# A change to a kernel

A Trainium2 kernel in Tile. Each change is traced through the code before it is run; then its result is given, and at the end why.

## The inputs

From the reference program:

~~~python
D_MODEL = 1024
BATCH = 1
SEQ = 1024
DEPTH = 1
GMLP_WIDTH = 512
GMLP_GROUPS = 8
GMLP_HEAD = GMLP_WIDTH // GMLP_GROUPS
CHUNK = 128
S5_WIDTH = 256
S5_GROUP_CH = 16
S5_GROUPS = S5_WIDTH // S5_GROUP_CH
S5_STATE = 64
P_TOTAL = 2 * GMLP_WIDTH + S5_WIDTH + 2 * D_MODEL
N_EXPERTS = 16
CAPACITY_FACTOR = 2
EXPERT_FF = 2048
EPS = 1e-6
HEAD_DIM = 128
HEADS_PER_GROUP = 4
DILATION_GROUPS = ((128, 1), (512, 4), (2048, 16))
N_GROUPS = 3
ATT_WIDTH = HEADS_PER_GROUP * HEAD_DIM
QKV_WIDTH = N_GROUPS * ATT_WIDTH
BAND_BLOCK = 128
LRU_WIDTH = D_MODEL
LRU_BLOCKS = 16
LRU_BLOCK_DIM = LRU_WIDTH // LRU_BLOCKS
CONV_WIDTH = 4
LRU_C = 8.0
N_BRANCHES = 2
NORM_EPS = 1e-6
NEG_INF = -1e30
SPLIT_SIZES = (QKV_WIDTH, QKV_WIDTH, QKV_WIDTH, ATT_WIDTH, LRU_WIDTH, LRU_WIDTH, N_BRANCHES * D_MODEL)
IN_WIDTH = 3 * QKV_WIDTH + ATT_WIDTH + 2 * LRU_WIDTH + N_BRANCHES * D_MODEL
_drawn_inputs = setup_inputs
def setup_inputs(seed=0):
    out = dict(first_inputs(seed))
    for name, value in second_inputs(seed + 1).items():
        if name != "x":
            out[name + "_2"] = value
    return out
def setup_inputs(seed=0):
    import zlib
    import numpy as np
    out = dict(_drawn_inputs(seed))
    spreads = {}
    factors = {'norm1_g': 3.227,
     'b_gate': 8.0,
     'gmlp_ln_g': 6.155,
     'gmlp_ln_b': 5.856,
     's5_lam_re': 200.0,
     's5_lam_im': 24.304,
     's5_log_dt': 79.424,
     's5_b_re': 149.784,
     's5_b_im': 140.304,
     's5_c_re': 172.504,
     's5_c_im': 107.4,
     's5_b_glu': 23.855,
     'norm2_g': 4.029,
     'final_g': 2.755,
     'b_mod_2': 4.299,
     'g_pre_2': 3.155,
     'conv_b_2': 6.723,
     'b_rg_2': 64.0,
     'b_ig_2': 64.0,
     'g_post_2': 11.455}
    for name, (base, spread) in spreads.items():
        noise = np.random.default_rng([zlib.crc32(name.encode()), seed]).standard_normal(out[name].shape)
        drawn = base * np.exp(spread * noise) if base else spread * noise
        out[name] = __import__('jax').numpy.asarray(drawn.astype(out[name].dtype))
    for name, factor in factors.items():
        out[name] = (out[name] * factor).astype(out[name].dtype)
    return out
~~~

## The kernel

This version passes the check below. Parts that the changes do not touch are left out, as marked.

~~~python
import math
import numpy as np
import concourse.bass as bass
import concourse.tile as tile
from concourse import mybir
from contextlib import ExitStack
F32 = mybir.dt.float32
FR = mybir.dt.float32r
BF = mybir.dt.bfloat16
I32 = mybir.dt.int32
AF = mybir.ActivationFunctionType
OP = mybir.AluOpType
# ... lines 13 to 26 left out
SMW = _lay([("ident", 128), ("anti", 128), ("ones", 128), ("g1", 8), ("bg", 16), ("bs", 8), ("bglu", 2),
            ("lre", 16), ("lim", 16), ("ldt", 16), ("dsk", 16), ("wr", 128), ("own", 16),
# ... lines 29 to 41 left out
def prep(inp):
# ... lines 43 to 53 left out
    def put(n, v):
        c, w = SM[n]
        sm[:v.shape[0], c:c + w] = v
    put("ident", np.eye(128, dtype=f))
    put("anti", np.eye(128, dtype=f)[::-1])
    put("ones", np.ones((128, 128), f))
    put("g1", a["norm1_g"][0].reshape(8, 128).T)
    put("bg", a["b_gate"][0].reshape(16, 128).T)
    put("bs", a["gmlp_b_s"][0].T)
    put("bglu", a["s5_b_glu"][0].reshape(2, 128).T)
    sp = lambda v: v.reshape(2, 8, 128).transpose(2, 0, 1).reshape(128, 16)
    put("lre", sp(a["s5_lam_re"][0]))
    put("lim", sp(a["s5_lam_im"][0]))
    put("ldt", sp(np.repeat(a["s5_log_dt"][0][:, :, None], 64, 2)))
    put("dsk", a["s5_d"][0].T)
    put("wr", a["w_router"][0].reshape(8, 128, 16).transpose(1, 0, 2).reshape(128, 128))
    put("g2c", a["norm2_g"][0].reshape(8, 128).T)
    colv = lambda v: v.reshape(-1, 128).T
    put("cT", colv(a["c_2"][0]))
    put("bsh", colv(a["b_mod_2"][0, :1024]))
    put("bsc", colv(a["b_mod_2"][0, 1024:2048]))
    put("gpre", colv(a["g_pre_2"][0]))
    put("fgc", colv(a["final_g"]))
# ... lines 77 to 90 left out
    put("own", (ee[:, None] == np.arange(16)[None, :]).astype(f))
# ... lines 92 to 131 left out
    o["wsT"] = np.ascontiguousarray(a["gmlp_w_s"][0].transpose(2, 0, 1)).reshape(128, 1024)
# ... lines 133 to 138 left out
class K:
    def __init__(s, tc, ins, ctx):
        s.tc, s.nc, s.i, s.ctx = tc, tc.nc, ins, ctx
        s.pp = ctx.enter_context(tc.tile_pool(name="pp", bufs=8, space=PSUM))
        s.dp = ctx.enter_context(tc.tile_pool(name="dp", bufs=1, space=DRAM))
        s.base = ctx.enter_context(tc.tile_pool(name="base", bufs=1))
        s.pool = s.base
# ... lines 146 to 161 left out
    def t(s, shape, tag, bufs=1, dt=F32, pool=None):
        return (pool or s.pool).tile(shape, dt, name=s.nm(tag), tag=tag, bufs=bufs)
    def g(s, tag, bufs=1, dt=F32, pool=None):
        return s.t([128, 1024], tag, bufs, dt, pool)
    NR, NH = 4, 3
    def a(s, dt=FR):
        return s.t([128, 1024], "A", 16, dt, s.base)
    MW = (1152, 1152, 1152, 1040, 1040, 1040)
    def m(s, q, n=1024, dt=F32):
        return s.t([128, s.MW[q]], f"m{q}", 1, dt, s.base)[:, :n]
    def wraw(s, n=1024):
        return s.t([128, n], "wr", s.NR, pool=s.base)
    def wload(s, src, eng=None):
        raw = s.wraw()
        (eng or s.nc.sync).dma_start(raw, src)
        return raw
    def split(s, raw, hi=None, lo=None, eng=None):
        if hi is None:
            hi = s.g("wh", s.NH, FR, s.base)
            lo = s.g("wl", s.NH, FR, s.base)
# ... lines 182 to 226 left out
    def expm1(s, x, n, new):
        v = s.nc.vector
        xc, k, r, p, e = (new(n) for _ in range(5))
        ki = new(n).bitcast(I32)
# ... lines 231 to 250 left out
class Pair:
    OPS = dict(P1="11", P2="12", P3="s4", P4="22", P5="s1", P6="s2", P7="s3")
    def __init__(s, k, srcs, places, part, done, new=None):
        s.k, s.o, s.part, s.done, s.t = k, places, part, done, None
        s.new = new or (lambda n: k.t([128, 1024 if n == "t12" else 512], n, 2 if n == "p1" else 1))
# ... lines 256 to 258 left out
    def sums(s, eng=None):
        eng = eng or s.k.nc.vector
        s.t = s.new("t12")
# ... lines 262 to 272 left out
    def D(s):
        k = s.k
        s.d = k.g("wh", k.NH, FR, k.base), k.g("wl", k.NH, FR, k.base)
        k.split(s.raw[0][:, 512:], s.d[0][:, :512], s.d[1][:, :512])
    def product(s, p, n, w, o, start):
        for kk in range(4):
# ... lines 279 to 282 left out
    def first(s):
# ... lines 284 to 286 left out
        s.p1 = s.new("p1")
# ... lines 288 to 291 left out
    def rest(s, after):
# ... lines 293 to 295 left out
        u2 = s.new("u2")
# ... lines 297 to 300 left out
        u5 = s.new("u5")
# ... lines 302 to 312 left out
class Mod:
    def __init__(s, k):
        s.k, s.n = k, 0
        c, nc = k.c, k.nc
        s.sc = k.t([128, 8], "msc", pool=k.base)
        nc.scalar.activation(s.sc, c("cT"), AF.Sigmoid)
        nc.vector.tensor_tensor(s.sc, s.sc, c("cT"), op=OP.mult)
        k.gs, k.sh = k.t([128, 8], "mgs", pool=k.base), k.t([128, 8], "msh", pool=k.base)
        k.gpd = k.dp.tile([128, 1024], F32, name="gpd", tag="gpd")
    def step(s, tag):
        k, nc = s.k, s.k.nc
        V = nc.vector
        th, kk = s.n // 8, s.n % 8
        s.n += 1
        raw = k.wload(k.i["w_mod"][kk * 128:(kk + 1) * 128, th * 1024:(th + 1) * 1024])
        if kk == 0:
            s.acc = k.g(tag)
            V.tensor_scalar(s.acc, raw, s.sc[:, 0:1], None, op0=OP.mult)
        else:
            V.scalar_tensor_tensor(s.acc, raw, s.sc[:, kk:kk + 1], s.acc, op0=OP.mult, op1=OP.add)
        if kk < 7:
            return
        c = k.c
        ones = c("ones")
        if th < 2:
            p = k.ps("pb")
            for m in range(8):
                k.mm(p[:, m:m + 1], s.acc[:, m * 128:(m + 1) * 128], ones[:, :1], True, True)
            if th == 0:
                V.tensor_tensor(k.sh, p[:, :8], c("bsh"), op=OP.add)
            else:
                V.tensor_tensor(k.gs, p[:, :8], c("bsc"), op=OP.add)
                V.scalar_tensor_tensor(k.gs, k.gs, 1.0, c("gpre"), op0=OP.add, op1=OP.mult)
                V.tensor_tensor(k.gs, k.gs, c("fgc"), op=OP.mult)
        else:
            gp, bg = k.wraw(), k.wraw()
            for t, n in ((gp, "gpost"), (bg, "bgate2")):
                a = k.i[n]
                nc.sync.dma_start(t, bass.AP(tensor=a.tensor, offset=a.offset, ap=[[0, 128], [1, 1024]]))
            for h in range(2):
                hs = slice(h * 512, h * 512 + 512)
                p = k.ps("pb")
                k.mm(p, ones, s.acc[:, hs], True, True)
                V.tensor_tensor(bg[:, hs], p, bg[:, hs], op=OP.add)
                V.tensor_tensor(gp[:, hs], gp[:, hs], bg[:, hs], op=OP.mult)
            nc.sync.dma_start(k.gpd, gp)
def block2(k, out, dbg=None):
    nc, i, c = k.nc, k.i, k.c
    V, S, SY, GP = nc.vector, nc.scalar, nc.sync, nc.gpsimd
# ... lines 362 to 364 left out
    halves = [slice(0, 512), slice(512, 1024)]
# ... lines 366 to 368 left out
    sq = k.t([128, SQW], "sq", pool=k.base)
# ... lines 370 to 376 left out
        SY.dma_start(t, bass.AP(tensor=a.tensor, offset=a.offset, ap=[[0, 128], [1, 1024]]))
    class Spill:
        def __init__(s, dst):
            s.dst = dst
        def one(s, h, p):
            st = k.t([128, 512], "st", 2)
            S.activation(st, p, AF.Copy)
            SY.dma_start(s.dst[:, halves[h]], st)
        def two(s, h, a, b):
            st = k.t([128, 512], "st", 2)
            V.tensor_tensor(st, a, b, op=ADD)
            SY.dma_start(s.dst[:, halves[h]], st)
    class Keep:
        def __init__(s, dst):
            s.dst = dst
        def one(s, h, p):
            S.activation(s.dst[:, halves[h]], p, AF.Copy)
        def two(s, h, a, b):
            V.tensor_tensor(s.dst[:, halves[h]], a, b, op=ADD)
    class Merge:
        def __init__(s, m, q):
            s.dst, s.gate = yd[m], k.m(q)
            SY.dma_start(s.gate, mgd[8 + m])
            S.activation(s.gate, s.gate, AF.Sigmoid)
        def one(s, h, p):
            st = k.t([128, 512], "st", 2)
            V.tensor_tensor(st, p, s.gate[:, halves[h]], op=MUL)
            SY.dma_start(s.dst[:, halves[h]], st)
        def two(s, h, a, b):
            st = k.t([128, 512], "st", 2)
            V.tensor_tensor(st, a, b, op=ADD)
            V.tensor_tensor(st, st, s.gate[:, halves[h]], op=MUL)
            SY.dma_start(s.dst[:, halves[h]], st)
    hgd = [dram(f"hgd{f}") for f in range(8)]
    hsd = {n: [dram(f"h{n}d{x}") for x in range(2)] for n in ("s1", "s2", "s3", "s4")}
# ... lines 412 to 416 left out
    col = dict(q=Q0, k=K0, v=V0)
    running, pending = [], []
    def tick():
        if running and next(running[0], running) is running:
# ... lines 421 to 441 left out
    def part(n, kk, of=ops):
        sl = slice((kk % 2) * 512, (kk % 2) * 512 + 512)
        return tuple(z[kk // 2][:, sl] for z in of[n])
    def pairs(n):
# ... lines 446 to 449 left out
        return Pair(k, [src for src, _ in cols[n]], [mk for _, mk in cols[n]], lambda x, kk: part(x, kk, ops if n < NI else gops), done)
    lam = cq("lam")
    z8 = lambda: k.t([128, 8], k.nm("sp"), pool=pq)
    ax, s_, s2, pz, mx = z8(), z8(), z8(), z8(), z8()
    m8, p4 = z8(), z8()
    def softplus():
        hold(V.scalar_tensor_tensor(ax, lam, -1.0, lam, op0=MUL, op1=OP.min), 3)
        z, _ = k.expm1(ax, 8, lambda n: z8())
        V.tensor_scalar(s2, z, 2.0, None, op0=ADD)
        V.reciprocal(s2, s2)
        V.tensor_tensor(s_, z, s2, op=MUL)
        V.tensor_tensor(s2, s_, s_, op=MUL)
        V.tensor_scalar(pz, s2, 1.0 / 19, None, op0=MUL)
        for n in (17, 15, 13, 11, 9, 7, 5, 3):
            V.scalar_tensor_tensor(pz, pz, 1.0 / n, s2, op0=ADD, op1=MUL)
# ... lines 465 to 469 left out
    def lru(f, u):
# ... lines 471 to 474 left out
        ws = [tuple(k.t([128, 128], n + q, 1, FR) for q in "hl") for n in ("wrg", "wig")]
        for raw, w in zip((uc, r), ws):
# ... lines 477 to 480 left out
        for j in (1, 2, 3):
            V.scalar_tensor_tensor(uc, u[:, 3 - j:1027 - j], cw[:, j:j + 1], uc, op0=MUL, op1=ADD)
            yield
        if "uc" in dbg:
            SY.dma_start(dbg["uc"][f * 128:(f + 1) * 128, :], uc)
        yield
        uh, ul = k.split(uc, k.m(4, 1024, FR), k.m(3, 1024, FR))
        yield
        P = []
        for wh, wl in ws:
            for hs in halves:
                P.append(k.ps("pb"))
                k.mm3(P[-1], wh, wl, uh[:, hs], ul[:, hs], True, True)
            if not P[2:]:
                yield
        ig, d = k.m(3), k.m(4)
        for p, (b, o, hs) in zip(P, ((b, o, hs) for b, o in (("brg", r), ("big", ig)) for hs in halves)):
            S.activation(o[:, hs], p, AF.Sigmoid, bias=cq(b)[:, fs])
        yield
# ... lines 500 to 503 left out
        yield
        S.activation(r, r, AF.Copy, scale=0.5, bias=0.5)
        V.scalar_tensor_tensor(d, t, 1.0, r, op0=ADD, op1=MUL)
        yield
        V.scalar_tensor_tensor(r, d, -2.0, r, op0=ADD, op1=MUL)
        S.activation(t, t, AF.Sqrt)
        yield
        V.tensor_scalar(d, r, -2.0, -1.0, op0=MUL, op1=ADD)
        yield
# ... lines 513 to 515 left out
        yield
        S.activation(sg, sg, AF.Silu)
        V.tensor_tensor(uc, uc, r, op=MUL)
        yield
# ... lines 520 to 522 left out
        yield
        V.tensor_tensor(r, r, sg, op=MUL)
        SY.dma_start(hgd[f], r)
    def sums():
        lo, hi = halves
        todo = None
        for x in range(5):
            if x < 4:
# ... lines 531 to 533 left out
                yield
            if todo:
                put, g_, r_, t_ = todo
                GP.tensor_tensor(t_[:, lo], g_[:, hi], r_[:, hi], op=ADD)
                put("s1", t_[:, lo])
                GP.tensor_tensor(g_[:, hi], g_[:, lo], g_[:, hi], op=SUB)
                put("s3", g_[:, hi])
                yield
                GP.tensor_tensor(t_[:, hi], t_[:, lo], g_[:, lo], op=SUB)
                put("s2", t_[:, hi])
                GP.tensor_tensor(r_[:, lo], r_[:, lo], t_[:, hi], op=SUB)
                put("s4", r_[:, lo])
                yield
            todo = (lambda n, z, x=x: SY.dma_start(hsd[n][x // 2][:, halves[x % 2]], z)), g, r, t
# ... lines 548 to 557 left out
    class Head:
# ... lines 559 to 567 left out
        def turn_v(s):
            s.v = k.m(3)
            for h in range(2):
# ... lines 571 to 573 left out
                S.activation(s.v[:, halves[h]], p, AF.Copy)
# ... lines 575 to 628 left out
    def attention():
# ... lines 630 to 633 left out
        yield
        yield
        for x in range(len(units) + 1):
# ... lines 637 to 644 left out
            yield
# ... lines 646 to 651 left out
            yield
# ... lines 653 to 658 left out
        for j in range(4):
            R = nxt
            yield
# ... lines 662 to 670 left out
            yield
# ... lines 672 to 678 left out
            for g in range(3):
                V.tensor_tensor(o3[g], o3[g], bc(w[:, g], 2, 128), op=MUL)
                yield
            V.tensor_tensor(o3[0], o3[0], o3[1], op=ADD)
            yield
# ... lines 684 to 686 left out
            yield
            for h, hs in enumerate(halves):
# ... lines 689 to 693 left out
    xs = [k.a(F32) for _ in range(8)]
    def room(n):
        z = [k.g("S", 12, FR) if n in ("s2", "s3", "s4") else k.a() for _ in range(4)]
# ... lines 697 to 705 left out
    y, yh, yl, oh = (k.g("S", 12, dt) for dt in (F32, FR, FR, FR))
# ... lines 707 to 710 left out
    for h, hs in enumerate(halves):
        S.activation(yh[:, hs], Dn[h], AF.Copy, scale=prob)
        V.scalar_tensor_tensor(yl[:, hs], Dn[h], prob, yh[:, hs], op0=MUL, op1=SUB)
    for h, hs in enumerate(halves):
# ... lines 715 to 717 left out
    p0, p1 = pairs(0), pairs(1)
    a2 = [k.g("S", 12) for _ in range(4)]
    for tt in range(4, 8):
        SY.dma_start(xs[tt], k.acc[rows(tt), :])
    F = [k.m(q) for q in range(4)]
# ... lines 723 to 749 left out
    va, vb = (k.t([128, 8], "sq1", 2) for _ in range(2))
    zs = []
    for t4 in range(4):
        for h, hs in enumerate(halves):
# ... lines 754 to 762 left out
    p0.A(GP)
# ... lines 764 to 766 left out
    p0.sums(GP)
    p1.sums(GP)
    a11 = [F[kk][:, :512] for kk in range(4)]
    a12 = [F[kk][:, 512:1024] for kk in range(4)]
    for kk in range(8):
        dst = (a11 + a12)[kk]
# ... lines 773 to 776 left out
    p0.B()
    hold(k.parts[1], 1)
    dg = norms(vb)
    p0.first()
    room("s1")
    room("s2")
    a21 = [z[:, :512] for z in a2]
    a22 = [z[:, 512:] for z in a2]
    s1 = [k.m(4 + kk // 2)[:, :1024] if kk % 2 == 0 else None for kk in range(4)]
    s1 = [s1[kk // 2 * 2][:, (kk % 2) * 512:(kk % 2) * 512 + 512] for kk in range(4)]
    for kk in range(4):
        turned(1, kk, a21[kk], dg)
        turned(1, kk + 4, a22[kk], dg)
        V.tensor_tensor(s1[kk], a21[kk], a22[kk], op=ADD)
        V.tensor_tensor(a21[kk], a11[kk], a21[kk], op=SUB)
        V.tensor_tensor(a11[kk], s1[kk], a11[kk], op=SUB)
        split("s2", kk, a11[kk])
        GP.tensor_tensor(a12[kk], a12[kk], a11[kk], op=SUB)
    p1.first()
    p0.second()
# ... lines 797 to 799 left out
    room("s3")
    p0.C()
    p0.D()
    for n, z in (("s1", s1), ("s3", a21), ("22", a22)):
        for kk in range(4):
            split(n, kk, z[kk])
    room("s4")
    for kk in range(4):
        x = split("s4", kk, a12[kk])
# ... lines 809 to 812 left out
    def gload(n):
        raws[n] = []
        for x in range(2):
# ... lines 816 to 821 left out
            for y, hs in enumerate(halves):
                SY.dma_start(z[:, hs], hgd[(4 if n[1] == "2" else 0) + 2 * x + y][:, halves[n[0] == "2"]])
    def gput(n, then=None):
        z = [k.g("S", 12, FR) if n in ("s2", "s3", "s4") else k.a() for _ in range(4)]
# ... lines 826 to 830 left out
    def gated(js):
        for j in js:
            o, g = k.m((4 + j) % 6), k.wraw()
# ... lines 834 to 841 left out
    late = {(NI - 1, 3): lambda: gput("11", "s1"), (NI - 1, 0): lambda: gput("s2", "s3"), (NI - 1, 1): lambda: gput("12", "s4"),
            (NI - 1, 2): lambda: gput("s1", "22"), (NI - 1, 4): lambda: gput("s3"), (NI, 3): lambda: gput("s4"), (NI, 0): lambda: gput("22"),
            (NP - 2, 0): lambda: gated((0, 1)), (NP - 1, 0): lambda: osplit((0, 1)), (NP - 1, 1): lambda: gated((2, 3)),
            (NP - 1, 2): lambda: osplit((2, 3))}
    pair = [p0, p1]
    for n in range(NP):
        if n > 1:
            if n == NI - 1:
                while running:
                    tick()
                for z in ("11", "s2", "12"):
                    gload(z)
            pair[n].first()
# ... lines 855 to 859 left out
        if n + 1 < NP and n:
            pair.append(pairs(n + 1))
        def after(x):
            if x == 3:
                if n > 1:
                    pair[n].second()
                    pair[n].D()
            elif n + 1 < NP:
                if n or x:
                    (pair[n + 1].A, pair[n + 1].B, pair[n + 1].C)[x]()
# ... lines 870 to 874 left out
        pair[n].rest(after)
# ... lines 876 to 881 left out
    B = lambda dt=FR: k.g("B", 16, dt)
    def fproj(w, nk, xh, xl):
        raw = k.wraw()
        n = nk * 128
        SY.dma_start(raw[:, :n], w)
        wh, wl = k.g("wh", k.NH, FR, k.base), k.g("wl", k.NH, FR, k.base)
        k.split(raw[:, :n], wh[:, :n], wl[:, :n])
        ps = []
        for hs in halves:
            p = k.ps("pa")
            for kk in range(nk):
                cs = slice(kk * 128, kk * 128 + 128)
                k.mm3(p, wh[:, cs], wl[:, cs], xh[kk][:, hs], xl[kk][:, hs], kk == 0, kk == nk - 1)
            ps.append(p)
        return ps
    oh, ol = zip(*O)
    M, wo = [], []
    for m in range(8):
# ... lines 900 to 904 left out
        for h, hs in enumerate(halves):
# ... lines 906 to 916 left out
    for tt in range(8):
# ... lines 918 to 923 left out
        for h, hs in enumerate(halves):
# ... lines 925 to 935 left out
        for h, hs in enumerate(halves):
# ... lines 937 to 940 left out
def block1(k, dbg=None):
    nc, i = k.nc, k.i
    V, S, PE, SY, GP = nc.vector, nc.scalar, nc.tensor, nc.sync, nc.gpsimd
# ... lines 944 to 951 left out
    k.pb = PB.__enter__()
    P1 = k.tc.tile_pool(name="P1", bufs=1)
    k.pool = P1.__enter__()
    w_in, xT = i["w_in"], i["xT"]
    ws_p, xh, xl = [], [], []
    for kk in range(8):
        raw = k.wload(xT[kk * 128:(kk + 1) * 128, :])
        if kk % 4 == 0:
            ws_p.append(k.split(k.wload(w_in[4, kk // 4])))
        h, l = k.a(), k.a()
        S.activation(h, raw, AF.Copy, scale=c("g1")[:, kk:kk + 1])
        V.scalar_tensor_tensor(l, raw, c("g1")[:, kk:kk + 1], h, op0=OP.mult, op1=OP.subtract)
        xh.append(h)
        xl.append(l)
    s5raw = k.g("s5raw")
    SY.dma_start(s5raw, i["s5"])
    pv = [k.split(k.wload(w_in[2, q])) for q in range(2)]
    ps_s = [k.ps("pb") for _ in range(4)]
    for kk in range(8):
        wh, wl = ws_p[kk // 4]
        for j in range(8):
            o = ps_s[j // 2][:, (j % 2) * 256:(j % 2) * 256 + 256]
            sl = slice(j, T, 8)
            cs = slice((kk % 4) * 256, (kk % 4) * 256 + 256)
            k.mm3(o, xh[kk][:, sl], xl[kk][:, sl], wh[:, cs], wl[:, cs], kk == 0 and j % 2 == 0, kk == 7)
    vs = [k.g("U", 4, pool=k.pb) for _ in range(4)]
    def project(c0, hc, pc=None, pair=False):
        pc = pc or [k.split(k.wload(w_in[c0 // 256 + hc, q])) for q in range(2)]
        for tt in range(8):
            if not pair or tt % 2 == 0:
                p = k.ps()
            o = p[:, tt % 2 * 256:tt % 2 * 256 + 256] if pair else p[:, :256]
            for kk in range(8):
                wh, wl = pc[kk // 4]
                cs = slice((kk % 4) * 256, (kk % 4) * 256 + 256)
                sl = slice(tt * 128, tt * 128 + 128)
                k.mm3(o, xh[kk][:, sl], xl[kk][:, sl], wh[:, cs], wl[:, cs], kk == 0, kk == 7)
            yield o, tt, vs[tt // 2][:, (tt % 2) * 512 + hc * 256:(tt % 2) * 512 + hc * 256 + 256]
    ssq = k.t([128, 8], "ssq")
    xpv = i["xp"].rearrange("(c j) d -> c j d", j=8)
    for j in range(8):
        xj = k.m(j % 4)
        SY.dma_start(xj, xpv[:, j, :])
        S.activation(k.m(4 + j % 2), xj, AF.Square, accum_out=ssq[:, j:j + 1])
    V.tensor_scalar(ssq, ssq, 1.0 / D, EPS, op0=OP.mult, op1=OP.add)
    r_p = k.rsqrt(ssq, 8, "rq")
    rd = k.m(4)
    V.tensor_tensor(rd.rearrange("p (c j) -> p c j", j=8), bc(ident, 2, 8), bc(r_p, 1, 128), op=OP.mult)
    r_bc = k.g("r_bc", pool=k.pb)
    for h in range(2):
        p = k.ps("pb")
        k.mm(p, ones, rd[:, h * 512:(h + 1) * 512], start=True, stop=True)
        S.activation(r_bc[:, h * 512:(h + 1) * 512], p, AF.Copy)
    r_t = k.t([128, 8], "r_t", pool=k.pb)
    V.tensor_tensor(rd.rearrange("p (n t) -> p n t", n=8), r_bc.rearrange("p (n t) -> p n t", n=8), bc(ident, 1, 8), op=OP.mult)
    V.tensor_reduce(r_t, rd.rearrange("p (n t) -> p n t", n=8), axis=AX.X, op=OP.add)
    ss = [k.g("s", 2) for _ in range(2)]
    for j in range(8):
        for hf in range(2):
            p = ps_s[j // 2][:, (j % 2) * 256 + hf * 128:(j % 2) * 256 + hf * 128 + 128].rearrange("p (g h) -> p g h", h=16)
            S.activation(ss[hf].rearrange("p (g j h) -> p g j h", g=8, j=8)[:, :, j, :], p, AF.Copy, scale=r_p[:, j:j + 1])
    v0 = list(project(512, 0, pv, True))
    pv = [k.split(k.wload(w_in[3, q])) for q in range(2)]
    if "s" in dbg:
        for hf in range(2):
            SY.dma_start(dbg["s"][:, hf * 1024:(hf + 1) * 1024], ss[hf])
    def put_v(o, tt, d):
        S.activation(d, o, AF.Gelu, scale=r_t[:, tt:tt + 1])
    def put_u(o, tt, d):
        t = k.t([128, 512], "gt", 2)[:, :256]
        S.activation(t, o, AF.Gelu, scale=r_t[:, tt:tt + 1])
        V.tensor_tensor(d, d, t, op=OP.mult)
    halves = [slice(0, 512), slice(512, 1024)]
    sd = {(n, kk): k.dp.tile([128, 1024], F32, name=f"{n}x{kk}", tag=f"{n}x{kk}") for n in ("s1", "s2", "s3", "s4") for kk in range(4)}
    def combine(kk):
        x = [k.wload(xT[f * 128:(f + 1) * 128, :]) for f in (kk, kk + 4)]
        for z, f in zip(x, (kk, kk + 4)):
            S.activation(z, z, AF.Copy, scale=c("g1")[:, f:f + 1])
        a11, a21, a12, s1 = (z[:, h] for z in x for h in halves)
        V.tensor_tensor(s1, a21, s1, op=OP.add)
        V.tensor_tensor(a21, a11, a21, op=OP.subtract)
        V.tensor_tensor(a11, s1, a11, op=OP.subtract)
        V.tensor_tensor(a12, a12, a11, op=OP.subtract)
        for n, z in (("s2", a11), ("s1", s1), ("s3", a21), ("s4", a12)):
            t = k.t([128, 1024], "wr", k.NR, FR, k.base)
            k.split(z, *(t[:, h] for h in halves))
            SY.dma_start(sd[n, kk], t.bitcast(F32))
    gd = [k.dp.tile([128, 1024], F32, name=f"gd{m}", tag=f"gd{m}") for m in range(16)]
    def gate(m):
        wh, wl = k.split(k.wload(i["w_ing"][m, 0]))
        for nh in range(2):
            p = k.ps()
            gt = k.t([128, 512], "gt", 2)
            ns = slice(nh * 512, nh * 512 + 512)
            for kk in range(8):
                cs = slice(kk * 128, kk * 128 + 128)
                k.mm3(p, wh[:, cs], wl[:, cs], xh[kk][:, ns], xl[kk][:, ns], kk == 0, kk == 7)
            V.tensor_tensor(gt, p, r_bc[:, ns], op=OP.mult)
            S.activation(gt, gt, AF.Sigmoid, bias=c("bg")[:, m:m + 1])
            SY.dma_start(gd[m][:, ns], gt)
    def layernorm(n):
        v = vs[n // 2][:, (n % 2) * 512:(n % 2) * 512 + 512]
        st = k.t([128, 6], "bst", 2)
        ag = k.t([128, 2], "bag", 2)
        V.bn_stats(st, v)
        V.bn_aggr(ag, st)
        ve = k.t([128, 1], "bve", 2)
        V.tensor_scalar(ve, ag[:, 1:2], EPS, None, op0=OP.add)
        rs = k.rsqrt(ve, 1, "bn")
        V.tensor_scalar(v, v, ag[:, 0:1], rs, op0=OP.subtract, op1=OP.mult)
        V.tensor_tensor(v, v, ln[:, :512], op=OP.mult)
        V.tensor_tensor(v, v, ln[:, 512:], op=OP.add)
    def spatial(g):
        p = k.ps()
        vg = lambda q: vs[q].rearrange("p (n c) -> p n c", n=2)[:, :, g * 64:(g + 1) * 64]
        for q in range(4):
            k.mm(p[:, q * 128:(q + 1) * 128], wsT[:, g * 128:(g + 1) * 128], vg(q), start=True, stop=True)
        for q in range(4):
            S.activation(vg(q), p[:, q * 128:(q + 1) * 128].rearrange("p (n c) -> p n c", n=2), AF.Identity, bias=c("bs")[:, g:g + 1])
    gen = s5(k, s5raw, ss)
    next(gen)
    wsT, ln = k.g("wsT"), k.g("ln")
    for a in v0:
        put_v(*a)
    for a in project(512, 1, pv):
        put_v(*a)
    SY.dma_start(wsT, i["wsT"])
    for q, n in enumerate(("lng", "lnb")):
# ... lines 1080 to 1102 stand in the diff
    mod = Mod(k)
    class Gate:
        def __init__(s, m):
            s.m = m
        def put(s, h, gt, p):
            V.tensor_tensor(gt, p, r_bc[:, halves[h]], op=OP.mult)
            S.activation(gt, gt, AF.Sigmoid, bias=c("bg")[:, s.m:s.m + 1])
            SY.dma_start(gd[s.m][:, halves[h]], gt)
        def one(s, h, p):
            s.put(h, k.t([128, 512], "gt", 2), p)
        def two(s, h, a, b):
            gt = k.t([128, 512], "gt", 2)
# ... lines 1115 to 1129 stand in the diff
        f, h = {"11": (kk, 0), "12": (kk + 4, 0), "22": (kk + 4, 1), "s4": (kk, 1)}[n]
        return xh[f][:, halves[h]], xl[f][:, halves[h]]
    places = lambda m: [lambda: Gate(m), lambda: Gate(m + 1)]
    pairs = [None] * 16
    def pair(m):
        def new(n):
# ... lines 1136 to 1142 stand in the diff
    p0 = pairs[8]
    p0.A()
# ... lines 1145 to 1150 stand in the diff
        if m > 8:
            pairs[m].first()
        if m < 14:
            pair(m + 2)
        def after(x):
            if x == 3:
                if m > 8:
                    pairs[m].second()
                    pairs[m].D()
            elif m < 14:
                (pairs[m + 2].A, pairs[m + 2].B, pairs[m + 2].C)[x]()
            if m > 8:
                mod.step("ln")
        pairs[m].rest(after)
        for _ in range(2 if 8 < m < 14 else 0):
            mod.step("ln")
    if "y5" in dbg:
        for hf in range(2):
            SY.dma_start(dbg["y5"][hf * 128:(hf + 1) * 128, :], yT[hf])
    P1.__exit__(None, None, None)
    raw = k.wraw()
    SY.dma_start(raw[:, :SRW], i["sr"])
    S.activation(sr, raw[:, :SRW], AF.Copy)
    k.same, k.later, k.before, k.slots, k.cj = (sr[:, SR[n][0]:SR[n][0] + SR[n][1]] for n in ("same", "later", "before", "slots", "cj"))
    P2 = k.tc.tile_pool(name="P2", bufs=1)
    k.pool = P2.__enter__()
    yh, yl = [], []
    for hf in range(2):
        h, l = k.split(yT[hf], k.m(2 * hf, 1024, FR), k.m(2 * hf + 1, 1024, FR))
        yh.append(h)
        yl.append(l)
    wg = k.wraw()
    SY.dma_start(wg[:, :512], i["w_glu"][0, 0])
    wgh, wgl = k.g("wh", k.NH, FR, k.base), k.g("wl", k.NH, FR, k.base)
    k.split(wg[:, :512], wgh[:, :512], wgl[:, :512])
    bh, bl = [], []
    for m in range(2):
        sg = k.m(4 + m)
        for nh in range(2):
            p = k.ps()
            ns = slice(nh * 512, nh * 512 + 512)
            for kk in range(2):
                cs = slice(kk * 256 + m * 128, kk * 256 + m * 128 + 128)
                k.mm3(p, wgh[:, cs], wgl[:, cs], yh[kk][:, ns], yl[kk][:, ns], kk == 0, kk == 1)
            S.activation(sg[:, ns], p, AF.Sigmoid, bias=c("bglu")[:, m:m + 1])
        V.tensor_tensor(sg, sg, yT[m], op=OP.mult)
        if "br_b" in dbg:
            SY.dma_start(dbg["br_b"][m * 128:(m + 1) * 128, :], sg)
        h, l = k.split(sg, *((k.g("bb", 2, FR), k.g("bb", 2, FR)) if m == 0 else (k.g("r_bc", 1, FR, k.pb), k.g("yT", 2, FR, k.pb))))
        bh.append(h)
        bl.append(l)
    ah, al = [], []
    for m in range(4):
        h, l = k.g("ab", 8, FR), k.g("ab", 8, FR)
        for nh in range(2):
            p = k.ps("pb")
            for n in range(4 * nh, 4 * nh + 4):
                k.tr(p[:, (n % 4) * 128:(n % 4) * 128 + 128], vs[n // 2][:, (n % 2) * 512 + m * 128:(n % 2) * 512 + m * 128 + 128], ident)
            ns = slice(nh * 512, nh * 512 + 512)
            S.activation(h[:, ns], p, AF.Copy)
            V.tensor_tensor(l[:, ns], p, h[:, ns], op=OP.subtract)
        ah.append(h)
        al.append(l)
    mt = [[(k.a(), k.a()) for _ in range(2)] for _ in range(4)]
    for m in range(8):
        raw = k.wraw()
        SY.dma_start(raw[:, :768], i["w_ups"][m, 0])
        wh, wl = k.g("wh", k.NH, FR, k.base), k.g("wl", k.NH, FR, k.base)
        k.split(raw[:, :768], wh[:, :768], wl[:, :768])
        ga, gb = k.m(2 * (m % 2)), k.m(2 * (m % 2) + 1)
        SY.dma_start(ga, gd[m])
        SY.dma_start(gb, gd[8 + m])
        for nh in range(2):
            ns = slice(nh * 512, nh * 512 + 512)
            pa, pb = k.ps(), k.ps()
            for kk in range(4):
                cs = slice(kk * 128, kk * 128 + 128)
                k.mm3(pa, wh[:, cs], wl[:, cs], ah[kk][:, ns], al[kk][:, ns], kk == 0, kk == 3)
            for kk in range(2):
                cs = slice(512 + kk * 128, 512 + kk * 128 + 128)
                k.mm3(pb, wh[:, cs], wl[:, cs], bh[kk][:, ns], bl[kk][:, ns], kk == 0, kk == 1)
            V.tensor_tensor(ga[:, ns], pa, ga[:, ns], op=OP.mult)
            V.tensor_tensor(gb[:, ns], pb, gb[:, ns], op=OP.mult)
        V.tensor_tensor(ga, ga, gb, op=OP.add)
        if "merged" in dbg:
            SY.dma_start(dbg["merged"][m * 128:(m + 1) * 128, :], ga)
        for q in range(4):
            h, l = (z.rearrange("p (m j c) -> p m j c", m=4, j=2)[:, m % 4] for z in mt[q][m // 4])
            k.split(ga.rearrange("p (c j) -> p j c", j=8)[:, 2 * q:2 * q + 2, :], h, l)
    P2.__exit__(None, None, None)
    PB.__exit__(None, None, None)
    P3 = k.tc.tile_pool(name="P3", bufs=1)
    k.pool = P3.__enter__()
    wo = [k.split(k.wload(i["w_out"][q * 128:(q + 1) * 128, :]), *((k.g("wo", 12, FR), k.g("wo", 12, FR)) if q > 1 else ())) for q in range(8)]
    rt = Router(k)
    accv = k.acc.rearrange("(c j) d -> c j d", j=8)
    for j in range(8):
        xj = k.wload(xpv[:, j, :])
# ... lines 1249 to 1260 left out
        for _ in range(2 if j < 4 else 0):
            mod.step("ln")
# ... lines 1263 to 1265 left out
class Router:
    def __init__(s, k):
# ... lines 1268 to 1275 left out
        s.w = k.t([128, 128], "rw", pool=k.base)
        nc.vector.tensor_tensor(s.w.rearrange("p (k e) -> p k e", k=8), c("wr").rearrange("p (k e) -> p k e", k=8), bc(c("g2c"), 2, 16), op=OP.mult)
        s.P = k.t([128, 8, 16], "P", pool=k.base)
        s.rows = k.m(3)
        s.work = k.m(4)
    def tile(s, j, x1):
# ... lines 1282 to 1284 left out
        b = k.base
# ... lines 1286 to 1300 left out
        for kk in range(8):
# ... lines 1302 to 1334 left out
    def turned(s, b, c0, n):
# ... lines 1336 to 1339 left out
        t = k.t([128, 64], "rv", 2, pool=k.base)[:, :m]
# ... lines 1341 to 1371 left out
    def finish(s):
# ... lines 1373 to 1375 left out
        b = k.base
# ... lines 1377 to 1387 left out
        gt, ge, cnt = wk[:, :128], wb[:, :128], k.t([128, 2], "rcn", pool=b)
        V.tensor_scalar(gt, p[:, :128], tt, 0.0, op0=OP.is_gt, op1=OP.add, accum_out=cnt[:, 0:1])
# ... lines 1390 to 1404 left out
        V.scalar_tensor_tensor(sel, sel, 0.0, gt, op0=OP.add, op1=OP.add, accum_out=cnt[:, 1:2])
# ... lines 1406 to 1412 left out
        st = k.t([128, 128], "slotT", 1, BF, k.base)
        V.tensor_scalar(st, p[:, :128], -1.0, None, op0=OP.add)
        return st
def s5(k, raw, ss):
    nc, c = k.nc, k.c
    V, S, PE, SY = nc.vector, nc.scalar, nc.tensor, nc.sync
# ... lines 1419 to 1426 left out
    dt, _ = k.expm1(c("ldt"), 16, t16)
# ... lines 1428 to 1433 left out
    kk, r = t16(), t16()
    MAG = 12582912.0
    V.tensor_scalar(kk, th, 1.0 / (2 * math.pi), MAG, op0=MUL, op1=ADD)
    V.tensor_scalar(kk, kk, MAG, None, op0=SUB)
# ... lines 1438 to 1455 left out
    n2, wr, wi = t16(), t16(), t16()
# ... lines 1457 to 1465 left out
    cdiv(wr, mr, li, c("lre"), c("lim"), ADD)
# ... lines 1467 to 1488 left out
    tt(t2_, B[:, 0], W(wr), MUL)
    tt(t3_, B[:, 0], W(wi), MUL)
    tt(B[:, 0], t2_, t_, SUB)
    tt(t_, B[:, 1], W(wr), MUL)
    tt(B[:, 1], t3_, t_, ADD)
    def cmul(*many):
        for step in range(6):
            for (dr, di), (ar, ai), (br, bi), (t0, t1) in many:
                if step == 0:
                    tt(dr, ar, br, MUL)
                elif step == 1:
                    tt(t0, ai, bi, MUL)
                elif step == 2:
                    tt(di, ar, bi, MUL)
                elif step == 3:
                    tt(t1, ai, br, MUL)
                elif step == 4:
# ... lines 1506 to 1508 left out
    yT = k.yT = []
    for qd in range(4):
        yield
        p0 = 2 * qd
        def col(a):
            return a.rearrange("p (e q) -> p e q", e=2)[:, :, p0:p0 + 2]
# ... lines 1515 to 1517 left out
        bq = lambda v, r: v[:, r].rearrange("p (e q) h -> p e q h", e=2)[:, :, p0:p0 + 2]
# ... lines 1519 to 1540 left out
        ET = []
        for r in range(2):
            p = k.ps("pb", 4)
            for e in range(2):
                for q in range(2):
                    k.tr(p[:, (2 * e + q) * 128:(2 * e + q) * 128 + 128], BL[r][:, e, q].rearrange("p n h -> p (n h)"), ident)
            E = k.t([128, 516], f"s5E{r}")[:, :512]
            S.activation(E, p, AF.Copy)
            ET.append(E)
        dd = k.t([16, 4, 16], "s5D")
        tt(dd, bc(ident[:16, :16], 1, 4), bc(c("dsk")[:16, 4 * qd:4 * qd + 4], 2, 16), MUL)
        M = k.g("s5M")
        Mv = M.rearrange("p (e g n) -> p e g n", e=2, g=4)
        for e in range(2):
            KK = k.m(5)[:16, :960].rearrange("p (g n) -> p g n", g=4)
            nc.gpsimd.memset(KK[:, :, :112], 0.0)
            p = k.ps("pb", 4)
            for q in range(2):
                for r in range(2):
                    k.mm(p[:16, q * 256:(q + 1) * 256], BL[r][:, e, q, 7 - 7 * e, :], CB[r][:, e, q, :, :128], start=(r == 0), stop=(r == 1))
            S.activation(KK[:, :, 112:], p[:16, :].rearrange("p (g n) -> p g n", g=4), AF.Copy)
            if e == 0:
                tt(KK[:, :, 112:128], KK[:, :, 112:128], dd, ADD)
            for j in range(8):
                o = 16 * (j if e else 7 - j)
                SY.dma_start(Mv[16 * j:16 * j + 16, e], KK[:, :, o:o + 128])
        rot = k.g("s5rot")
        rv = [rot[:, r * 512:(r + 1) * 512].rearrange("p (e q c) -> p e q c", e=2, q=2) for r in range(2)]
        V.memset(rv[0][:, :, :, 0:1], 1.0)
        V.memset(rv[1][:, :, :, 0:1], 0.0)
        m = 1
        while m < 128:
            tv = [tm[:, r * 512:r * 512 + 4 * m].rearrange("p (e q c) -> p e q c", e=2, q=2) for r in range(2)]
            cmul(([v[:, :, :, m:2 * m] for v in rv], [v[:, :, :, :m] for v in rv], [bc(col(a), 3, m) for a in U[8 * m]], tv))
            m *= 2
        dk = bc(col(ea[:, 16:]), 3, 128)
        hf, g0 = qd // 2, 4 * (qd % 2)
        Uq = k.m(5)
        for e in range(2):
            p = k.ps("pb", 4)
            for g in range(4):
                a = ss[hf][:, (g0 + g) * 128:(g0 + g) * 128 + 128]
                if e == 0:
                    k.tr(p[:, g * 128:(g + 1) * 128], a, ident)
                else:
                    k.mm(p[:, g * 128:(g + 1) * 128], a, anti, start=True, stop=True)
            S.activation(Uq[:, e * 512:(e + 1) * 512], p, AF.Copy)
        X = []
        for r in range(2):
            p = k.ps("pb", 4)
            for e in range(2):
                for q in range(2):
                    for gl in range(2):
                        d = 2 * e + q
                        k.mm(p[gl * 64:gl * 64 + 64, d * 128:d * 128 + 128], ET[r][:, d * 128 + gl * 64:d * 128 + gl * 64 + 64],
                                  Uq[:, e * 512 + (2 * q + gl) * 128:e * 512 + (2 * q + gl) * 128 + 128], start=True, stop=True)
            X.append(p)
        rr, ri = rot[:, :512], rot[:, 512:]
        Z = k.m(3)
        W_ = k.m(2, 1152)
        zr, zi = Z[:, :512], Z[:, 512:]
        tv, tw = tm[:, :512], tm[:, 512:]
        tt(zr, X[0], rr, MUL)
        tt(tv, X[1], ri, MUL)
        tt(zi, X[1], rr, MUL)
        tt(tw, X[0], ri, MUL)
        tt(zr, zr, tv, ADD)
        tt(zi, zi, tw, SUB)
        wr_, wi_ = W_[:, :512], W_[:, 512:1024]
        for d in range(4):
            ds = slice(128 * d, 128 * d + 128)
            for w_, z_ in ((wr_, zr), (wi_, zi)):
                V.tensor_tensor_scan(out=w_[:, ds], data0=dk[:, d // 2, d % 2], data1=z_[:, ds], initial=0.0, op0=MUL, op1=ADD)
        St = [k.t([128, 516], f"s5E{r}").rearrange("p (d c) -> p d c", d=4) for r in range(2)]
        v3 = lambda a: a.rearrange("p (d c) -> p d c", d=4)
        for r in range(2):
            nc.gpsimd.memset(St[r][:, :, 0:1], 0.0)
        tt(St[0][:, :, 1:], v3(wr_), v3(rr), MUL)
        tt(v3(tv), v3(wi_), v3(ri), MUL)
        tt(St[1][:, :, 1:], v3(wr_), v3(ri), MUL)
# ... lines 1621 to 1626 stand in the diff
            for q in range(2):
                for r in range(2):
                    k.mm(p[:, q * 256:(q + 1) * 256], St[r][:, 2 * e + q, 0:128], CB[r][:, e, q, :, 16:], start=(r == 0), stop=False)
                for gl in range(2):
                    g = 2 * q + gl
                    k.mm(p[:, g * 128:(g + 1) * 128], Uq[:, e * 512 + g * 128:e * 512 + g * 128 + 128], Mv[:, e, g, :], start=False, stop=(gl == 1))
            ov = oq[:, e * 512:(e + 1) * 512].rearrange("p (j g h) -> p g j h", j=8, g=4)
            S.activation(ov, p.rearrange("p (g j h) -> p g j h", g=4, j=8), AF.Copy)
        if qd % 2 == 0:
            yt = k.g("yT", 2, pool=k.pb)
            yT.append(yt)
        rows = slice((qd % 2) * 64, (qd % 2) * 64 + 64)
        yv = yt.rearrange("p (c j) -> p j c", j=8)
        for jh in range(2):
            p = k.ps("pb", 4)
            for j in range(4 * jh, 4 * jh + 4):
                o = p[rows, (j % 4) * 128:(j % 4) * 128 + 128]
                k.mm(o, oq[:, j * 64:j * 64 + 64], ident, start=True, stop=False)
                k.mm(o, oq[:, 512 + (7 - j) * 64:512 + (7 - j) * 64 + 64], anti, start=False, stop=True)
            S.activation(yv[rows, 4 * jh:4 * jh + 4, :], p[rows, :].rearrange("p (j c) -> p j c", j=4), AF.Gelu)
    yield
def moe(k, dbg=None):
    nc, i, c = k.nc, k.i, k.c
    V, S, SY, GP = nc.vector, nc.scalar, nc.sync, nc.gpsimd
    dbg = dbg or {}
    ident = c("ident")
    PM = k.tc.tile_pool(name="PM", bufs=1)
    k.pool = PM.__enter__()
    NE, NF = 16, 2048
    cnt = [0]
    turns = ["A"] * 16 + ["wr"] * 4 + ["mr"] * 4
    first = ["A"] * 16 + ["th", "tl"] + ["wr"] * 4 + ["mr"] * 4 + [5, 4]
    MH = 3
    def piece(src):
        n = cnt[0]
        cnt[0] += 1
        q = first[n] if n < len(first) else turns[(n - len(first)) % len(turns)]
        raw = (k.a(F32) if q == "A" else k.wraw() if q == "wr" else k.g("mr", 4) if q == "mr"
               else k.m(q) if q in range(6) else k.g(q))
        if len(first) + 3 <= n < len(first) + 6:
            x = GP.dma_start(raw, src)
            k.tc.add_manual_dep(x.ins, k.rows.ins.name, ORDER, reason="the rows first")
        else:
            SY.dma_start(raw, src)
        h, l = (k.g("wh", k.NH, FR, k.base), k.g("wl", k.NH, FR, k.base)) if n % 2 == 0 else (k.g("mh", MH, FR), k.g("ml", MH, FR))
        a = S.activation(h, raw, AF.Copy)
        if n < 6:
            k.tc.add_manual_dep(a.ins, k.route.ins.name, ORDER, reason="routing first")
        (GP if n < 6 else V).tensor_tensor(l, raw, h, op=OP.subtract)
        return h, l
    def gather(e):
        oh = k.t([128, 8, 128], "oh", 1, BF)
        sl = k.slotT.rearrange("p (j e) -> p j e", j=8)[:, :, e]
        x = V.tensor_tensor(oh, bc(k.slots, 1, 8), bc(sl, 2, 128), op=OP.is_equal)
        if e == 1:
            k.tc.add_manual_dep(x.ins, k.first.ins.name, ORDER, reason="the first expert first")
        p = k.ps("pb")
        cj = k.cj.rearrange("p (j t) -> p j t", t=2)
        for j in range(8):
            k.mm(p[:, :2], oh[:, j, :], cj[:, j, :], j == 0, j == 7)
        a = k.t([128, 1], "ixa", 2)
        ix = k.t([128, 1], "ix", 3, I32) if e < NE - 1 else k.t([128, 1], "lix", 1, I32, k.base)
        S.activation(a, p[:, 0:1], AF.Copy, scale=8.0)
        x = V.tensor_tensor(ix, a, p[:, 1:2], op=OP.add)
        if e == 0:
            k.first = x
        if e == NE - 1:
            k.token = k.t([128, 1], "token", pool=k.base)
            V.tensor_tensor(k.token, a, p[:, 1:2], op=OP.add)
        xs = k.m(e % 2, 1040)
        x = GP.indirect_dma_start(out=xs, out_offset=None, in_=k.h2[:, :],
                                  in_offset=bass.IndirectOffsetOnAxis(ap=ix[:, :1], axis=0))
        if e == 0:
            k.rows = x
        return ix, xs
    def transposed(src, tag, bufs):
        h, l = k.g(tag + "h", bufs, FR), k.g(tag + "l", bufs, FR)
        for q in range(2):
            p = k.ps("pb")
            for m in range(4):
# ... lines 1707 to 1712 left out
        for kk in range(8):
# ... lines 1714 to 1724 left out
    def gate(u):
        e, h = units[u]
        G[u] = [k.ps("pa") for _ in range(2)]
        product(lambda kk: i["w_gate"][e, h, kk], X[e][2], True, True, G[u])
    def up(u):
# ... lines 1730 to 1733 left out
        P = [k.ps("pa") for _ in range(2)]
# ... lines 1735 to 1738 left out
    def down(u, tag="t"):
        e, h = units[u]
        x = transposed(hid[u], tag, 1 if tag == "t" else 2)
        if h == 0:
            Dn[e] = [k.ps("pb") for _ in range(2)]
        product(lambda kk: i["w_down"][e, h * 1024 + kk * 128:h * 1024 + kk * 128 + 128, :], x, h == 0, h == 1, Dn[e])
        if h == 1:
            ix, xs, _ = X[e]
# ... lines 1747 to 1756 left out
    gate(0)
    n = len(units)
    for u in range(n - 1):
# ... lines 1760 to 1765 left out
        gate(u + 1)
# ... lines 1767 to 1791 left out
~~~

## The check

Each version is built for the chip and then run in the instruction-level simulator with its race detector on. The run must end, and the outputs must be finite and agree with the reference within bounds. A version can fail by a data race, a semaphore race, a deadlock, NaN or inf, wrong values, a read of memory that it has not written, or a refusal by the build. The simulator fills memory that was never written with NaN and refuses most reads of bytes that still belong to an earlier tile. Tile gives a tile its slot at its first write; tiles of one tag take their slots in the order in which the code first writes them, while other ready work may be reordered; a deadlock over slots is found when the kernel is built.

## Change 1, to the kernel above

~~~diff
--- before.py
+++ after.py
@@ -1080,23 +1080,22 @@
         a = i[n]
         SY.dma_start(ln[:, q * 512:(q + 1) * 512], bass.AP(tensor=a.tensor, offset=a.offset, ap=[[0, 128], [1, 512]]))
     next(gen)
+    combine(0)
     for m in range(4):
         gate(m)
         layernorm(2 * m)
         layernorm(2 * m + 1)
     next(gen)
+    combine(1)
     for m in range(4, 7):
         gate(m)
-        combine(m - 4)
     for g in range(8):
         spatial(g)
     next(gen)
-    combine(3)
     for hc in range(2):
         for a in project(0, hc):
             put_u(*a)
     next(gen)
-    yT = k.yT
     if "br_a" in dbg:
         for q in range(4):
             SY.dma_start(dbg["br_a"].rearrange("(n t) c -> t n c", t=128)[:, 2 * q:2 * q + 2, :], vs[q].rearrange("p (n c) -> p n c", n=2))
@@ -1115,15 +1114,7 @@
             V.tensor_tensor(gt, a, b, op=OP.add)
             s.put(h, gt, gt)
     gate(7)
-    spare = dict(s2=[k.g(n, b, FR) for n, b in (("s", 2), ("s", 2), ("s5raw", 1), ("s5M", 1))],
-                 s1=[k.m(q, 1024, FR) for q in range(4)],
-                 s3=[k.g("s5rot", 1, FR), k.g("wsT", 1, FR), k.m(4, 1024, FR), k.m(5, 1024, FR)])
-    for n in ("s2", "s1", "s3"):
-        for kk in range(4):
-            SY.dma_start(spare[n][kk].bitcast(F32), sd[n, kk])
-    for kk in range(4):
-        for z, h in zip((xh, xl), halves):
-            SY.dma_start(z[kk][:, halves[1]].bitcast(F32), sd["s4", kk][:, h])
+    spare = {}
     def part(n, kk):
         if n in spare:
             return tuple(spare[n][kk][:, h] for h in halves)
@@ -1136,7 +1127,7 @@
             if n == "u2":
                 return pairs[m].p1
             if n == "p1":
-                return k.t([128, 516], f"s5E{m // 2 % 2}")[:, :512]
+                return k.g("ln")[:, :512] if m == 8 else k.t([128, 516], f"s5E{m // 2 % 2}")[:, :512]
             return k.t([128, 512], "gt", 2) if n == "u5" else k.g("s5t")
         pairs[m] = Pair(k, [i["w_ing"][m, 0], i["w_ing"][m + 1, 0]], places(m), part, lambda n: None, new)
     pair(8)
@@ -1145,6 +1136,18 @@
     p0.B()
     p0.first()
     p0.second()
+    next(gen)
+    yT = k.yT
+    combine(3)
+    spare.update(s2=[k.g(n, b, FR) for n, b in (("s", 2), ("s", 2), ("s5raw", 1), ("s5M", 1))],
+                 s1=[k.m(q, 1024, FR) for q in range(4)],
+                 s3=[k.g("s5rot", 1, FR), k.g("wsT", 1, FR), k.m(4, 1024, FR), k.m(5, 1024, FR)])
+    for n in ("s2", "s1", "s3"):
+        for kk in range(4):
+            SY.dma_start(spare[n][kk].bitcast(F32), sd[n, kk])
+    for kk in range(4):
+        for z, h in zip((xh, xl), halves):
+            SY.dma_start(z[kk][:, halves[1]].bitcast(F32), sd["s4", kk][:, h])
     p0.C()
     p0.D()
     for m in range(8, 16, 2):
@@ -1621,6 +1624,8 @@
         tt(v3(tw), v3(wi_), v3(rr), MUL)
         tt(St[0][:, :, 1:], St[0][:, :, 1:], v3(tv), SUB)
         tt(St[1][:, :, 1:], St[1][:, :, 1:], v3(tw), ADD)
+        if qd == 3:
+            yield
         oq = k.m(3)
         for e in range(2):
             p = k.ps("pb", 4)
~~~

### Trace

1. The hunks, in order.
 - Hunk 1 calls `combine(0)` before the first gate loop and `combine(1)` before the second, removes `combine(m - 4)` and the early `combine(3)`, and moves `yT = k.yT`.
 - Hunk 2 replaces the loaded `spare` by `{}`.
 - Hunk 3 gives pair 8 its "p1" from tag "ln".
 - Hunk 4 puts `next(gen)`, `yT`, `combine(3)`, the spare tiles and the `sd` loads between `p0.second()` and `p0.C()`.
 - Hunk 5 adds a `yield` in `s5` at qd 3, before `oq = k.m(3)`.

2. Generator count. `s5` formerly yielded at qd 0, 1, 2, 3 and at its end, five in all, and five `next(gen)` calls met them. There are now six yields. The calls are one after `gen = s5(...)`, one after the `ln` loads, one after the first gate loop, one after `spatial`, one after `put_u`, and one after `p0.second()`: six. The fifth stops inside qd 3 and the sixth finishes `s5`. No StopIteration arises, and the last rows of `yT` are still written.

3. State across the new yield. Still needed after it are, among others, `St` (tags s5E0, s5E1), `CB`, `Uq = k.m(5)` and `Mv` on s5M. Does pair 8 take one of these tags meanwhile? Its "p1" would have been s5E0, the live `St[0]`; hunk 3 moves it to `k.g("ln")[:, :512]`. The last printed reads of the old `ln` are in `layernorm(7)`, long before. In the pair loop `mod.step("ln")` runs only under `m > 8`. "t12" goes to `k.g("s5t")`; if `tm` has that tag (its allocation is left out), its last printed use, `tt(v3(tw), ...)` and the ADD after it, precedes the yield. No printed clash on these tags.

4. Spare tags. `k.m(5)`, s5M and s5rot are requested after the sixth `next(gen)`, so `Uq` and `M` have had their last reads in code order. The loads into `xh[kk][:, halves[1]]` replace block "s4", while "11", "12" and "22" come from other blocks. With `spare = {}`, `part` for "11" or "12" falls through to `xh`, `xl`. Which products `first` and `second` form is left out; `OPS` names P1="11" and P2="12" as the first two entries, which fits an empty `spare`.

5. "wr" slots in the moved `combine(3)`. NR is 4. `combine` holds two raw tiles in `x` to its third split and needs a third slot for `t`. `p0.D()` later reads `s.raw[0][:, 512:]`, so if the left-out `A` loads through `wload`, at least one slot stays held: 1 + 2 + 1 = 4 fits. If `C` also needs `raw[1]`, 2 + 2 + 1 = 5 exceeds four, and the slots would deadlock unless the reads of `raw` in `C` and `D` are reordered ahead of the write of `t`. `C` is left out, so this stays possible but undecided.

6. Which `combine` calls remain? Before the change, `for m in range(4, 7)` gave `combine(m - 4)` = 0, 1, 2, and a separate line gave 3. After it, the calls are `combine(0)`, `combine(1)` and `combine(3)`. Is kk = 2 elsewhere? Between hunks 1 and 2 stand only `mod = Mod(k)` and class `Gate`; between 2 and 3 `part`, `places`, `pairs = [None] * 16` and the head of `pair`; between 3 and 4 `p0 = pairs[8]` and `p0.A()`. Nothing calls `combine(2)`.

7. Consequence. The only writer of `sd[n, kk]` is `SY.dma_start(sd[n, kk], t.bitcast(F32))` inside `combine(kk)`. The tiles `s1x2`, `s2x2`, `s3x2` and `s4x2` have their own tags in `k.dp`, so no other tile's data lies under those tags.
 - First trip of the load: n = "s2", kk = 0, written by `combine(0)`.
 - Middle trip: n = "s2", kk = 2, `SY.dma_start(spare["s2"][2].bitcast(F32), sd["s2", 2])` reads 128 × 1024 words that nothing wrote.
 - The same happens for s1 and s3 at kk = 2, and for `sd["s4", 2]` into `xh[2]`, `xl[2]`.
 - Last trip: kk = 3, written by `combine(3)`.
 No wait can repair this, because there is no write to wait for.

8. Forecast. The missing `combine(2)` is certain on every schedule: the spare loads copy DRAM tiles that were never written. If the run went on, NaN would enter the "s1" to "s4" products of the gate pairs. The slot count of step 5 is only possible and rests on unseen lines. The first failure expected is a read of unwritten memory, at the load of `sd["s2", 2]`.

Verdict before the run: it reads memory that it has not written, or goes out of bounds (chance of passing: 3 in 100).

### Result

The version produced NaN or inf.

~~~text
NonfiniteError: s2x2_636 has 131072 nan elements, 100%
~~~

## Trying a fix

Steps 6 and 7 found this: no call of `combine(2)` remains, so DRAM tile `s2x2` (`s2x2_636`, 131072 elements = 128 × 1024, 100% NaN) is never written before `spare` reads it. The repair supplies that call after `spatial`, where `combine(3)` formerly stood; this also fills kk = 2 of s1, s3 and s4.

~~~diff
--- before.py
+++ after.py
@@ -1093,4 +1093,5 @@
         spatial(g)
     next(gen)
+    combine(2)
     for hc in range(2):
         for a in project(0, hc):
~~~

All sixteen `sd` tiles now have a writer ahead of their loads. The added call needs three of the four "wr" slots and stands where a call of the same shape stood before, so a slot deadlock there is unlikely; the later `combine(3)` already got through the build. What could still show is a fault that the NaN hid, such as a wrong operand of pair 8 read while `spare` is empty, or a race around the moved loads. Chance of passing: 87 in 100.

The patched version passed the check.

The run confirms that the one added call removes the NaN, and that no second fault stood behind it in the simulator; the patched version was not run on a chip. It cures the fault: the missing data are now written, no order between existing instructions is forced, and the moved `combine(0)`, `combine(1)` and `combine(3)` and the late loads stay. The place after `spatial` is one choice; another printed place ahead of the loads, such as beside `combine(3)`, could serve too.

## Why change 1 failed

The rule comes from the code and the check: every tile read needs a writer, and the loads of `sd` run over all four kk. Before the change, the third trip of `combine(m - 4)`, at m = 6, wrote the tiles of kk = 2. A chip would be harmed too, because by the code the gate products of the pairs would take whatever bytes lay in that DRAM; this was not run.

The trace in hindsight. Steps 6 and 7 decided it, by listing the calls of `combine` and matching them with the loads of `sd`. The read of unwritten DRAM was reported as NaN in the tile itself, not in a product.

Step 5 rested on the left-out `A` and `C`. The first message comes from a run, so the build had found no slot deadlock, and the patched version passes with `combine(3)` still between `p0.second()` and `p0.C()`; that doubt is settled. Step 3 on the tag of `tm`, and step 4 on the products of `first` and `second`, also rested on unseen lines. The pass shows no fault there, but it does not show what those lines hold.

To carry over. When a loop that makes one producer call per index is unrolled and its calls are moved apart, list the indices still produced and compare them with those the later loads read.
